# A change to a kernel

A Trainium2 kernel in raw Bass. Each change is traced through the code before it is run; then its result is given, and at the end why.

## The inputs

From the reference program:

~~~python
D_MODEL = 1024
BATCH = 1
SEQ = 256
DEPTH = 1
SSM_HEADS = 16
SSM_HEAD_DIM = 64
SSM_WIDTH = SSM_HEADS * SSM_HEAD_DIM
SSM_GROUPS = 2
SSM_STATE = 128
CONV_WIDTH = 4
CHUNK = 128
CONV_DIM = SSM_WIDTH + 2 * SSM_GROUPS * SSM_STATE
ATT_HEADS = 16
ATT_HEAD_DIM = 64
ATT_WIDTH = ATT_HEADS * ATT_HEAD_DIM
Q_BLOCK = 128
MIX_WIDTH = SSM_WIDTH + ATT_WIDTH
D_FF = 4 * D_MODEL
SPLITS = [SSM_WIDTH,
          SSM_WIDTH + CONV_DIM,
          SSM_WIDTH + CONV_DIM + SSM_HEADS,
          SSM_WIDTH + CONV_DIM + SSM_HEADS + ATT_WIDTH,
          SSM_WIDTH + CONV_DIM + SSM_HEADS + 2 * ATT_WIDTH,
          SSM_WIDTH + CONV_DIM + SSM_HEADS + 3 * ATT_WIDTH]
IN_COLS = SPLITS[-1] + ATT_HEADS
DEEPNORM_ALPHA = (2.0 * DEPTH) ** 0.25
DEEPNORM_BETA = (8.0 * DEPTH) ** -0.25
LN_EPS = 1e-5
RMS_EPS = 1e-5
DEPTH_2 = 2
N_MIXERS = 4
N_MEM = 256
EPS = 1e-6
NEG = -1e30
D_FF_2 = ((8 * D_MODEL // 3 + 255) // 256) * 256
POOL_WINDOWS = (2, 4, 8, 16)
NSA_HEADS = 16
def setup_inputs(seed=0):
    out = dict(first_inputs(seed))
    for name, value in second_inputs(seed + 1).items():
        if name != "x":
            out[name + "_2"] = value
    return out
def setup_inputs(seed=0):
    import zlib
    import numpy as np
    out = dict(_drawn_inputs(seed))
    spreads = {}
    factors = {'b_ada': 3.237,
     'conv_b': 8.0,
     'ssm_norm_w': 3.103,
     'attn_norm_w': 3.121,
     'ln1_b': 5.349,
     'ln2_b': 5.633,
     'ffn1_norm_2': 5.324,
     'mix_norm_2': 3.997,
     'xattn_norm_2': 8.0,
     'mem_norm_2': 8.0,
     'ffn2_norm_2': 6.377,
     'pool_b_2': 3.204,
     'nsa_cmp_pos_2': 2.68,
     'final_norm_2': 2.804}
    for name, (base, spread) in spreads.items():
        noise = np.random.default_rng([zlib.crc32(name.encode()), seed]).standard_normal(out[name].shape)
        drawn = base * np.exp(spread * noise) if base else spread * noise
        out[name] = __import__('jax').numpy.asarray(drawn.astype(out[name].dtype))
    for name, factor in factors.items():
        out[name] = (out[name] * factor).astype(out[name].dtype)
    return out
~~~

## The kernel

This version passes the check below. Parts that the changes do not touch are left out, as marked.

~~~python
from contextlib import ExitStack
import concourse.bass as bass
from concourse import mybir
F32 = mybir.dt.float32
F32R = mybir.dt.float32r
ACT = mybir.ActivationFunctionType
ALU = mybir.AluOpType
AX = mybir.AxisListType
P = 128
S = 256
D = 1024
KC = D // P
# ... lines 13 to 22 left out
RING = 4
SLOT = 2048
AHEAD = 2
NEG = -1e30
ALPHA = 2.0 ** 0.25
EPS1, EPS2 = 1e-5, 1e-6
# ... lines 29 to 40 left out
STAGES = (_XMEM(0) + [("dtf", 1, 256), ("xbc", 6, SLOT), ("z", 4, SLOT), ("q", 4, SLOT),
# ... lines 42 to 44 left out
          + _FFN(1, 1) + [("nq", 4, SLOT), ("nkc", 1, SLOT), ("nvs", 1, SLOT),
                          ("nvc", 1, SLOT), ("nvw", 1, SLOT), ("cmpk", 2, SLOT),
                          ("nks", 1, SLOT), ("ng", 1, 384), ("nkw", 1, SLOT),
                          ("cmpv", 2, SLOT), ("xk1c", 2, SLOT), ("xv1", 4, SLOT), ("no", 4, SLOT)] + _XATTN(1) + _FFN(1, 2))
MOD_SLOTS, MOD_FIRST, MOD_LATE = 24, 8, 20
_FAMILIES = {
    "att": ([("fox", 32), ("xa0", 8), ("nsw", 64), ("xa1", 8)],
            {k: None for k in ("qk", "l", "p", "tp", "pt", "pv")} | {"o": 4}),
    "res": ([("wout", 1), ("ln1", 1), ("ffout", 1), ("ln2", 1), ("f1out0", 1), ("pool", 1), ("xo0", 1),
             ("f2out0", 1), ("f1out1", 1), ("no", 1), ("xo1", 1), ("f2out1", 1)],
            {"hi": 8, "lo": 8, "sq": 8, "acc": 8, "mean": 1, "root": 1}),
    "norm": ([("wout", 1), ("ffout", 1)],
             {"xsum": 5, "shift": 1, "cent": 8, "sq8": 8, "qsum": 6, "s1": 1, "mu": 1, "s2": 1, "m": 2, "var": 1,
              "c2": 8, "dev": 1, "rt": 1, "rb": 1, "xn": 8, "ax": 1}),
    "ffn": ([("ffin", 16), ("f1in0", 22), ("f2in0", 22), ("f1in1", 22), ("f2in1", 22)],
# ... lines 60 to 68 stand in the diff
_ODD = {("wout", "hi"): 0, ("wout", "lo"): 0, ("wout", "sq"): 0,
        ("wout", "acc"): 0, ("wout", "mean"): 0, ("wout", "root"): 0,
        ("ffout", "acc"): 0, ("ffout", "mean"): 0, ("ffout", "root"): 0,
        ("ln1", "sq"): 0, ("ln1", "acc"): 0, ("ln1", "mean"): 0, ("ln1", "root"): 0,
        ("ffout", "hi"): 0, ("ffout", "lo"): 0, ("ffout", "sq"): 0, ("ffin", "sg"): 0,
        ("f2out1", "hi"): 0, ("f2out1", "lo"): 0,
# ... lines 75 to 85 left out
        self.name, self.slots, self.size, self.n0, self.j0 = name, slots, size, n0, j0
        self.source, self.first = _PIECES.get(name, (name, 0))
# ... lines 88 to 95 left out
def build(nc, w, xT_d, memT_d, par_d, rows_d, cond_d, out_d):
    st = plan()
# ... lines 98 to 101 left out
    with ctx:
        def sb(name, shape, dt=F32, stack=ctx):
# ... lines 104 to 106 left out
        with ExitStack() as a:
            raw = [sb(f"raw{b}", [P, SLOT], F32, a) for b in range(RING)]
        w_lo = [sb(f"w_lo{b}", [P, SLOT], F32R) for b in range(RING)]
        w_hi = [sb(f"w_hi{b}", [P, SLOT], F32R) for b in range(RING)]
        X = sb("X", [P, KC, S])
        sb("ahead_of_x", [P, 240])
        x_hi = sb("x_hi", [P, KC, S], F32R)
        x_lo = sb("x_lo", [P, KC, S], F32R)
        sb("behind_x", [P, 152])
        memN = sb("memN", [P, KC, S])
        par = sb("par", [P, NPAR])
        rows = sb("rows", [P, 64])
        ident = sb("ident", [P, P])
# ... lines 120 to 122 left out
        ones_d = sb("ones_d", [P, P])
        ones = sb("ones", [P, P])
        zero = sb("zero", [P, 1])
        early = sb("early", [P, 1])
        eps1 = sb("eps1", [P, 1])
        eps2 = sb("eps2", [P, 1])
# ... lines 129 to 133 left out
        RT = sb("RT", [P, 2])
# ... lines 135 to 192 left out
        mh = place("mh", [P, KC, S], F32R, 48)
        ml = place("ml", [P, KC, S], F32R, 56)
        V0 = place("V0", [P, 2, D], F32, 16)
# ... lines 196 to 203 left out
        V = place("V", [P, 2, D], F32, 48)
# ... lines 205 to 224 left out
        band = place("band", [P, 4, 3 * P], F32, 54)
# ... lines 226 to 228 left out
        G = [pb(f"G{b}") for b in range(2)]
# ... lines 230 to 236 left out
        def q(name):
            key = SHARED[name][0] if name in SHARED else name.replace(".", "_")
            if key not in sems:
                sems[key] = sem(key)
            return sems[key]
        def nth(name, count):
            return (SHARED[name][1] if name in SHARED else 0) + count
        s_load = [sem(f"s_load{b}") for b in range(RING)]
        s_hi = sem("s_hi")
        s_lo = sem("s_lo")
        s_mm = sem("s_mm")
        s_ev = [sem(f"s_ev{b}") for b in range(2)]
# ... lines 249 to 283 left out
        def pc(name, k=0):
            return par[:, COL[name] + k:COL[name] + k + 1]
# ... lines 286 to 294 left out
        def taken(eng, j, i=0, groups=4):
            eng.wait_ge(s_ev[j % 2], j // 2 + 1 + i * (groups // 2))
        def all_taken(eng, j):
            for back in (1, 2):
                taken(eng, j - back)
        def tiles2(bank):
# ... lines 301 to 315 stand in the diff
                    sp.wait_ge(s_mm, n - RING + 1 + i * RING)
                sp.dma_start(raw[n % RING][:, 0:s.size], w[s.source][s.first + slot + i * RING]).then_inc(s_load[n % RING], 16)
            for s in st.values():
                turns = s.slots // RING
                if s.name == "xo0":
                    sp.wait_ge(s_mm, st["f1out0"].n0 + 16)
                    sp.wait_ge(s_spill, 32)
                    sp.dma_start(Xk[:], mem_kv[0]).then_inc(s_back, 16)
                    sp.dma_start(Xv[:], mem_kv[1]).then_inc(s_back, 16)
                if turns >= 2:
                    with sp.Fori(0, turns) as i:
                        for slot in range(RING):
                            load(s, slot, i)
                for slot in range(turns * RING if turns >= 2 else 0, s.slots):
                    if s.n0 + slot:
                        load(s, slot)
                    if s.n0 + slot == 1:
                        sp.dma_start(rows[:], rows_d).then_inc(s_rows, 16)
                        sp.dma_start(cond[:], cond_d).then_inc(s_rows, 16)
                    if s.n0 + slot == 5:
                        sp.dma_start(X[:], xT_d).then_inc(s_in, 16)
                    if s.name == "xbc" and slot == 4:
                        sp.wait_ge(q("kT.done"), nth("kT.done", 1))
                        sp.dma_start(mem_kv[0], kT[:]).then_inc(s_spill, 16)
                        all_taken(sp, st["dtf"].j0)
                        sp.dma_start(mem_kv[1], V0[:]).then_inc(s_spill, 16)
            for ft in range(KC):
                sp.wait_ge(q("final"), ft + 1)
                sp.dma_start(out_d[:, ft, :], T8[:, ft, :]).then_inc(s_out, 16)
            sp.wait_ge(s_out, 16 * KC)
        @block.tensor
        def _(pe):
            mm = nc.tensor.matmul
            def mm3(out, l_hi, l_lo, r_hi, r_lo, start, stop):
                mm(out, l_hi, r_hi, start=start, stop=False)
                mm(out, l_hi, r_lo, start=False, stop=False)
                return mm(out, l_lo, r_hi, start=False, stop=stop)
            def slot_begins(s, slot, j, i, groups):
                pe.wait_ge(s_lo, s.n0 + slot + 1 + i * RING)
                if j is not None and j >= 2:
                    pe.wait_ge(s_ev[j % 2], j // 2 + i * (groups // 2))
            def gemm_a(s, slot, j, x_h, x_l, kn=KC, nf=2, k0=0, start=True, stop=True,
                       ready=None, i=0, groups=4, between=None, at=(1, 0), in_halves=None):
                n = s.n0 + slot
                slot_begins(s, slot, j if start else None, i, groups)
                wh = w_hi[n % RING][:, 0:kn * nf * P].rearrange("p (k f c) -> p k f c", k=kn, f=nf)
                wl = w_lo[n % RING][:, 0:kn * nf * P].rearrange("p (k f c) -> p k f c", k=kn, f=nf)
                by_input = [(f, k) for k in range(kn) for f in range(nf)]
                by_output = [(f, k) for f in range(nf) for k in range(kn)]
                for f, k in by_input if ready else by_output:
                    if ready and f == 0:
                        pe.wait_ge(q(ready), nth(ready, k + 1))
                    if between and (f, k) == at:
                        between()
                    if (f, k) == in_halves:
                        for c in range(0, S, P):
                            mm(G[j % 2][:, f * S + c:f * S + c + P], wh[:, k, f, :], x_h[:, k0 + k, c:c + P],
                               start=False, stop=False)
                        mm(G[j % 2][:, f * S:f * S + S], wh[:, k, f, :], x_l[:, k0 + k, :], start=False, stop=False)
                        last = mm(G[j % 2][:, f * S:f * S + S], wl[:, k, f, :], x_h[:, k0 + k, :], start=False, stop=False)
                        continue
                    last = mm3(G[j % 2][:, f * S:f * S + S], wh[:, k, f, :], wl[:, k, f, :],
                               x_h[:, k0 + k, :], x_l[:, k0 + k, :], start and k == 0 and not (ready and f),
                               stop and k == kn - 1 and not (ready and f < nf - 1))
                last.then_inc(s_mm, 1)
            def gemm_b(s, slot, j, x_h, x_l, width=256, ready=None, k0=0):
                n = s.n0 + slot
                slot_begins(s, slot, j, 0, 4)
                wh = w_hi[n % RING][:, 0:KC * width].rearrange("p (k c) -> p k c", k=KC)
                wl = w_lo[n % RING][:, 0:KC * width].rearrange("p (k c) -> p k c", k=KC)
                for t in range(2):
                    for k in range(KC):
                        if ready and t == 0:
                            pe.wait_ge(q(ready), nth(ready, k + 1))
                        tk = slice(t * P, t * P + P)
# ... lines 391 to 414 stand in the diff
                wl = w_lo[s.n0 % RING][:, 0:KC * width].rearrange("p (k c) -> p k c", k=KC)
                for k in range(KC):
                    if ready:
                        pe.wait_ge(q(ready), nth(ready, k + 1))
                    last = mm3(G[s.j0 % 2][0:width, 0:S], wh[:, k, :], wl[:, k, :], x_hi[:, k, :], x_lo[:, k, :],
                               k == 0, k == KC - 1)
                last.then_inc(s_mm, 1)
            def narrow_turned(name, width):
                bank = G[st[name].j0 % 2]
                pe.wait_ge(q(f"{name}.rt"), nth(f"{name}.rt", 1))
                for t in range(2):
                    last = nc.tensor.transpose(bank[:, S + t * width:S + (t + 1) * width],
                                               accq[0:width, t * P:(t + 1) * P], ident[0:width, 0:width])
                last.then_inc(q(f"{name}.rb"), 1)
            def share(attention_name, at_, x_h, x_l, ready=None):
# ... lines 430 to 440 left out
                wh = w_hi[n % RING][:, :].rearrange("p (k c) -> p k c", k=KC)
                wl = w_lo[n % RING][:, :].rearrange("p (k c) -> p k c", k=KC)
# ... lines 443 to 451 left out
                if part == steps - 1:
                    last.then_inc(s_mm, 1)
# ... lines 454 to 461 left out
            def shift(name, tiles):
                pe.wait_ge(q(name + ".xsum"), nth(name + ".xsum", tiles - 1))
                mm(L[0][:, 0:S], ones_d[:], acc[:], start=True, stop=True).then_inc(q(name + ".shift"), 1)
# ... lines 465 to 468 left out
            def filling(name, turn):
                s = st[name]
                wh = w_hi[s.n0 % RING][:, :].rearrange("p (k f c) -> p k f c", k=KC, f=2)
                wl = w_lo[s.n0 % RING][:, :].rearrange("p (k f c) -> p k f c", k=KC, f=2)
# ... lines 473 to 487 left out
            def moments(name, s, nf, tiles, fill, rest_of_fill):
# ... lines 489 to 496 left out
                for ft in (KC - 2, KC - 1):
                    taken(pe, s.j0 + ft // nf)
                    first, last = ft == KC - 2 and not rest, ft == KC - 1
# ... lines 500 to 560 left out
                        last.then_inc(q(name + ".pv"), 1)
                    if beside:
                        beside(step)
            pe.wait_ge(q("consts.set"), nth("consts.set", 1))
            wh = w_hi[0][:, :].rearrange("p (k f c) -> p k f c", k=KC, f=2)
# ... lines 566 to 575 stand in the diff
            last.then_inc(s_mm, 1)
            def memory_mean():
                pe.wait_ge(q("mem.acc"), 1)
                by_token(T[0], T8[:, 0, :], True, True).then_inc(q("mem.mean"), 1)
            def memory_factor():
                pe.wait_ge(q("mem.rt"), nth("mem.rt", 1))
                for t in range(2):
# ... lines 583 to 590 stand in the diff
                       between=(lambda: narrow_turned("dtf", 32)) if slot == 0 else None, at=(0, 6))
            def z_slot(slot):
                gemm_b(st["z"], slot, st["z"].j0 + slot, x_hi, x_lo)
            pe.wait_ge(q("ssm.conv"), 4)
            for g in range(2):
                last = nc.tensor.transpose(L[0][:, g * P:(g + 1) * P], XB[:, 8 + g, 0:P], ident[:])
            last.then_inc(q("ssm.bt"), 1)
            for cg in range(4):
                c, g = divmod(cg, 2)
# ... lines 600 to 658 left out
                    chunk_states()
                if v == 3:
                    from_states()
            for slot in range(4):
                gemm_a(st["q"], slot, st["q"].j0 + slot, x_hi, x_lo, between=(lambda: within_chunk(7)) if slot == 0 else None)
# ... lines 664 to 670 stand in the diff
                          start=True, stop=True)
            all_taken(pe, st["wouta"].j0)
            pe.wait_ge(q("fox.bias"), 32)
            attention("fox", H, HD, lambda t: P * (t + 1), qk_fox, lambda h, c: V[:, c, h * HD:(h + 1) * HD],
                      lambda step: share("fox", step, hid_hi, hid_lo, ready="ssmt.lo"))
            gemm_a(st["wouta"], 3, st["wouta"].j0 + 3, hid_hi, hid_lo)
            transposes("foxt", AO, lambda half: pe.wait_ge(q("foxt.y"), nth("foxt.y", 2)))
            s = st["woutb"]
            for slot in range(4):
                gemm_a(s, slot, s.j0 + slot, hid_hi, hid_lo, k0=8, ready="foxt.lo" if slot == 0 else None,
                       between=(lambda: shift("wout", 4)) if slot == 2 else None)
            moments("wout", s, 2, 4, filling("xk1a", 0), 2 * KC - 6)
            def gemm_pair(s, ready, inside):
                for step in range(KC + 1):
                    for slot in range(2):
# ... lines 686 to 694 left out
                        wh = w_hi[n % RING][:, :].rearrange("p (k f c) -> p k f c", k=KC, f=2)
                        wl = w_lo[n % RING][:, :].rearrange("p (k f c) -> p k f c", k=KC, f=2)
# ... lines 697 to 699 left out
                        if k == KC - 1:
                            last.then_inc(s_mm, 1)
# ... lines 702 to 778 left out
            wh = w_hi[s.n0 % RING][:, :].rearrange("p (g k c) -> p g k c", g=4, k=2)
            wl = w_lo[s.n0 % RING][:, :].rearrange("p (g k c) -> p g k c", g=4, k=2)
            for g in range(4):
# ... lines 782 to 787 left out
                for t in range(2):
                    for k in range(2):
                        tk = slice(t * P, t * P + P)
# ... lines 791 to 814 left out
            def compression(b, s):
                pe.wait_ge(q("nsa.bk"), b + 1)
                for slot in range(2):
                    n = s.n0 + slot
                    slot_begins(s, slot, s.j0 if slot == 0 else None, 0, 4)
                    wh = w_hi[n % RING][:, :].rearrange("p (k c) -> p k c", k=KC)
                    wl = w_lo[n % RING][:, :].rearrange("p (k c) -> p k c", k=KC)
# ... lines 822 to 850 left out
            def first_values(parts):
                s = st["xv1"]
                wh = w_hi[s.n0 % RING][:, :].rearrange("p (k c) -> p k c", k=KC)
                wl = w_lo[s.n0 % RING][:, :].rearrange("p (k c) -> p k c", k=KC)
# ... lines 855 to 891 left out
            pe.wait_ge(q("nsa.zero"), 2)
# ... lines 893 to 910 left out
        def _(act):
# ... lines 912 to 914 left out
            def split(s, slot, i=0):
                n = s.n0 + slot
                act.wait_ge(s_load[n % RING], 16 * (n // RING + 1) + 16 * i)
                act_(w_hi[n % RING][:, 0:s.size], raw[n % RING][:, 0:s.size], ACT.Copy).then_inc(s_hi, 1)
            def splits_to(k):
                while at[0] <= min(k, len(split_order) - 1):
                    split(*split_order[at[0]])
                    at[0] += 1
            def result(s, slot, i=0):
                act.wait_ge(s_mm, s.n0 + slot + 1 + i * RING)
            def slim_copy(name, width):
                s = st[name]
                result(s, 0)
                act_(accq[0:width, :], G[s.j0 % 2][0:width, 0:S], ACT.Copy).then_inc(q(f"{name}.rt"), 1)
            def root(name, bank, eps, event=".mean", count=1, out=Rs[:]):
                act.wait_ge(q(name + event), nth(name + event, count))
                act_(out, bank, ACT.Sqrt, bias=eps[:]).then_inc(q(name + ".root"), 1)
            def copies(s, outs, func=ACT.Copy, scale=1.0):
                for slot in range(s.slots):
# ... lines 934 to 947 stand in the diff
                    act_(junk, src[:, t, :], ACT.Square, accum_out=rtok[:, t:t + 1]).then_inc(q(name + ".ss"), 1)
                    act.wait_ge(q(name + ".ss"), nth(name + ".ss", t + 1))
                act_(rtoks[:], rtok[:], ACT.Sqrt, bias=eps1[:], scale=1.0 / D).then_inc(q(name + ".root"), 1)
            def features_hi(name, chunk0, gain=None):
                for b in range(4):
                    act.wait_ge(q(name + ".tr"), nth(name + ".tr", b + 1))
                    for f in range(2):
                        ft = 2 * b + f
                        act_(hid_hi[:, chunk0 + ft, :], turn_bank[b][:, f * S:(f + 1) * S], ACT.Copy,
                             scale=pc(gain, ft) if gain else 1.0).then_inc(q(name + ".hi"), 1)
            def beside(attention_name, u, out):
                turn, parts = quarters(attention_name, u, 0)
                for part in parts:
# ... lines 961 to 964 left out
                    if part == 0:
                        act.wait_ge(s_load[n % RING], 16 * (n // RING + 1))
                    last = act_(w_hi[n % RING][:, c], raw[n % RING][:, c], ACT.Copy)
                    if part == 3:
                        last.then_inc(s_hi, 1)
# ... lines 970 to 973 left out
            def take_mem(name, slot):
                j = st[name].j0 + slot
                result(st[name], slot)
                act_(mem_out(name, slot), tiles2(G[j % 2]), ACT.Copy).then_inc(s_ev[j % 2], 1)
# ... lines 978 to 988 left out
            def hi_and_squares(name, ft, gain, squares=True):
                if gain:
                    act_(x_hi[:, ft, :], X[:, ft, :], ACT.Copy, scale=pc(*gain(ft))).then_inc(q(name + ".hi"), 1)
# ... lines 992 to 1004 left out
            def ffn_in(s, before, width, chunks):
                def slot_(slot, i=0):
                    j = s.j0 + slot
                    if chunks == 2:
                        result(s, slot, i)
                        act_(sg[slot % 2][:, :], G[j % 2][:, :], ACT.Relu).then_inc(s_ev[j % 2], 1)
# ... lines 1011 to 1015 left out
                    act_(hid_hi[:, bass.ds(c0, chunks), :], hb[slot % 2][:, 0:width].rearrange("p (k c) -> p k c", k=chunks),
                         ACT.Copy).then_inc(q(s.name + ".hi"), 1)
                for slot in range(4):
                    splits_to(s.n0 + slot + AHEAD)
                    if slot == 0 and before:
                        root(before, L[0][:, 0:S], eps2)
# ... lines 1022 to 1025 left out
                with act.Fori(0, turns) as i:
                    for slot in range(4, 8):
                        split(s, slot + AHEAD, i)
                        slot_(slot, i)
                at[0] += turns * RING
# ... lines 1031 to 1061 stand in the diff
                    act.wait_ge(q("h0mod.done"), nth("h0mod.done", 1))
                    for ft in range(KC):
                        for dst in (x_hi, T8)[:2 - ft % 2]:
                            last_ = act_(dst[:, ft, :], X[:, ft, :], ACT.Identity, bias=mod[:, ft:ft + 1],
                                         scale=mod1[:, 8 + ft:9 + ft])
                        last_.then_inc(q("h0.hi"), 1)
# ... lines 1068 to 1071 left out
            def exps():
# ... lines 1073 to 1075 left out
                act_(tok["e"][:], tok["mag"][:], ACT.Exp, scale=-1.0).then_inc(q("ssm.exp"), 1)
                act_(negA[:], rows[:, 32:48], ACT.Exp).then_inc(q("ssm.exp"), 1)
            def z_silu(slot):
# ... lines 1079 to 1083 left out
                act_(Zs[:, :, slot * 256:(slot + 1) * 256], tiles2(G[(z.j0 + slot) % 2]), ACT.Silu)\
                    .then_inc(s_ev[(z.j0 + slot) % 2], 1)
            splits_to(st["dtf"].n0 + AHEAD)
            slim_copy("dtf", 32)
            act.wait_ge(q("pad.set"), nth("pad.set", 1))
            for slot in range(s.slots):
# ... lines 1090 to 1095 left out
                act_(CX[:, f0:f0 + 2, 3:3 + S], tiles2(G[(s.j0 + slot) % 2]), ACT.Copy)\
                    .then_inc(s_ev[(s.j0 + slot) % 2], 1)
# ... lines 1098 to 1106 left out
            act_(BT[:], L[0][:, 0:S].rearrange("p (g c) -> p g c", g=2), ACT.Copy).then_inc(q("ssm.bts"), 1)
            z_silu(0)
            for b in range(4):
# ... lines 1110 to 1113 left out
                act_(XsT[:, t, fh * 512:(fh + 1) * 512], T[b % 2][:, :], ACT.Copy).then_inc(q("ssm.xt"), 1)
# ... lines 1115 to 1120 left out
            act_(cum[:], L[1][0:H, P:3 * P], ACT.Copy).then_inc(q("fox.sum"), 1)
            last_z = Zs[:, :, 768:1024]
            for u in range(8):
# ... lines 1124 to 1127 left out
                if u == 1:
# ... lines 1129 to 1131 left out
                    act_(last_z, tiles2(G[(z.j0 + 3) % 2]), ACT.Copy).then_inc(s_ev[(z.j0 + 3) % 2], 1)
                if u == 5:
                    splits_to(st["q"].n0 + 2)
                if u == 3:
                    for g in range(2):
                        act.wait_ge(q("ssm.state"), g + 1)
                        act_(STt[:, g, :], G[g][:, :], ACT.Copy).then_inc(q("ssm.st"), 1)
# ... lines 1139 to 1145 left out
            act_(rtoks[:], rtok[:], ACT.Sqrt, bias=eps1[:], scale=1.0 / D).then_inc(q("ssmt.root"), 1)
            s = st["q"]
            for slot in range(4):
                splits_to(s.n0 + slot + AHEAD)
                result(s, slot)
                for half in range(2):
                    rows_ = slice(half * HD, half * HD + HD)
                    last = act_(qz[half][rows_, 2 * slot:2 * slot + 2, :], tiles2(G[(s.j0 + slot) % 2])[rows_],
                                ACT.Copy, scale=0.125)
                last.then_inc(s_ev[(s.j0 + slot) % 2], 1)
                if slot == 3:
                    features_hi("ssmt", 0, "ssm_w")
            s = st["k"]
            for slot in range(4):
                splits_to(s.n0 + slot + AHEAD)
                result(s, slot)
                for half in range(2):
# ... lines 1163 to 1174 stand in the diff
                if half or t:
                    act.wait_ge(q("fox.ss"), 2 * half + t)
                act_(Ot[0][:], AO[:, t, half * 512:(half + 1) * 512], ACT.Square,
                     accum_out=rhalf[:, 2 * half + t:2 * half + t + 1]).then_inc(q("fox.ss"), 1)
            def beside_fox(u):
# ... lines 1180 to 1184 left out
            act_(early[:], zero[:], ACT.Sqrt)
# ... lines 1186 to 1192 left out
            act_(AO[:, 0, :], AO[:, 0, :], ACT.Copy, scale=rtok[:, 0:1]).then_inc(q("foxt.y"), 1)
            splits_to(st["wouta"].n0 + 3 + AHEAD)
            features_hi("foxt", 8, "attn_w")
            act.wait_ge(q("memN.done"), nth("memN.done", 1))
            def memory_hi(turn, tiles):
                for ft in tiles:
                    for dst in (m1h[turn][:, ft, :], m1f[turn][:, ft, :]):
                        last = act_(dst, memN[:, ft, :], ACT.Copy, scale=pc("mem", 8 + ft))
                    last.then_inc(q("m1.hi"), 1)
            def layer_norm(name, s, after, nf, per, tiles, fill, turn):
                if name != "wout":
                    act.wait_ge(q("ln1.x"), 1)
                    act_(X[:], X[:], ACT.Copy, scale=ALPHA).then_inc(q(name + ".ax"), 1)
# ... lines 1206 to 1221 left out
                act_(dev[:, 2:4], dev[:, 2:4], ACT.Sqrt, bias=eps1[:]).then_inc(q(name + ".dev"), 1)
# ... lines 1223 to 1228 left out
                act_(k1[turn][:], tiles2(O[1]), ACT.Copy).then_inc(q("k1_ev"), 1)
            def after1(ft):
                if ft == 0:
                    act.wait_ge(q("ln1.mod"), 1)
                for dst in (x_hi, T8):
                    last = act_(dst[:, ft, :], X[:, ft, :], ACT.Identity, bias=ln_mod[:, 1, ft:ft + 1],
                                scale=ln_mod[:, 0, ft:ft + 1])
                last.then_inc(q("ln1.hi"), 1)
            def after2(ft):
                act_(x_hi[:, ft, :], X[:, ft, :], ACT.Identity, bias=lnf[:, 1, ft:ft + 1], scale=lnf[:, 0, ft:ft + 1])
                act_(X[:, ft, :], X[:, ft, :], ACT.Identity, bias=pc("ln2_b", ft), scale=pc("ln2_g", ft))\
                    .then_inc(q("ln2.hi"), 1)
# ... lines 1241 to 1268 left out
            for g in (0, 2):
                act.wait_ge(q("pmix.mm"), g + 1)
                for t in range(2):
                    last = act_(UT[:, t, g * S:(g + 1) * S], pool_bank[g][:, t * S:(t + 1) * S], ACT.Copy,
                                scale=RT[:, t:t + 1])
# ... lines 1274 to 1376 left out
        def _(dve):
# ... lines 1378 to 1414 left out
            def splits_to(k):
                while at[0] <= min(k, len(split_order) - 1):
                    split(*split_order[at[0]])
                    at[0] += 1
            def result(s, slot, i=0):
                dve.wait_ge(s_mm, s.n0 + slot + 1 + i * RING)
# ... lines 1421 to 1454 left out
            def attention(name, heads, hd, keys, masks, base, take, beside_=lambda step: None, factors=None):
                units = [(h, t) for h in range(heads) for t in range(2)]
                per = 512 // hd
                for step in range(len(units) + 3):
                    if step < len(units):
# ... lines 1460 to 1464 left out
                        v.tensor_tensor_reduce(out=Lm[step % 2][:, 0:nk], in0=L[step % 2][:, 0:nk], in1=masks(t),
                                               scale=-1.0, scalar=3e38, op0=ALU.add, op1=ALU.min,
# ... lines 1467 to 1478 left out
                    for t in range(2):
# ... lines 1480 to 1483 left out
                        if step > 2 and (step - t) % (2 * per) == 0:
# ... lines 1485 to 1488 left out
                            cols = slice(base + t * heads + half * per, base + t * heads + (half + 1) * per)
# ... lines 1490 to 1503 left out
            def residual(name, s, nf, per, factor, gain):
                def lo(ft):
                    dve.wait_ge(q(name + ".hi"), nth(name + ".hi", ft + 1))
                    v.scalar_tensor_tensor(x_lo[:, ft, :], X[:, ft, :], pc(*gain(ft)), x_hi[:, ft, :].bitcast(F32),
                                           ALU.mult, ALU.subtract).then_inc(q(name + ".lo"), 1)
                for g in range(KC // nf):
# ... lines 1510 to 1525 left out
                    last.then_inc(q("pmix.u") if s.name == "pool" else s_ev[j % 2], 1)
# ... lines 1527 to 1532 left out
            def ffn_in(s, before, width, chunks, lead=RING, beside_=None):
                def lo(slot, i=0):
                    dve.wait_ge(q(s.name + ".hi"), nth(s.name + ".hi", slot + 1 + i * RING))
# ... lines 1536 to 1540 left out
                def slot_(slot, split_ahead, i=0):
                    j = s.j0 + slot
                    if chunks == 1:
                        result(s, slot, i)
                        v.tensor_tensor(gu[slot % 2][:], tiles2(G[j % 2]), bc(R[:].unsqueeze(1), [P, 2, S]), ALU.mult)\
                            .then_inc(s_ev[j % 2], 1)
# ... lines 1547 to 1560 left out
                for slot in range(lead):
# ... lines 1562 to 1566 left out
                turns = (s.slots - AHEAD - lead) // RING
                with dve.Fori(0, turns) as i:
                    for slot in range(lead, lead + RING):
                        slot_(slot, lambda: split(s, slot + AHEAD, i), i)
                at[0] += turns * RING
                for slot in range(lead + RING * turns, s.slots):
# ... lines 1573 to 1593 stand in the diff
                                par[:, COL["pool_s"]:COL["pool_s"] + 8], ALU.mult))
            dve.wait_ge(q("cact"), 1)
            splits_to(AHEAD)
            for slot, count in enumerate((1, 2, 3, 4, 6, 8)):
                modulations_to(count)
                splits_to(slot + AHEAD)
                if slot == 1:
                    dve.wait_ge(q("mem.root"), 1)
                    v.reciprocal(RT[:], RTs[:]).then_inc(q("mem.rt"), 1)
# ... lines 1603 to 1606 left out
            for ft in range(KC):
# ... lines 1608 to 1610 left out
                dve.wait_ge(q("h0.hi"), ft + 1)
                v.tensor_tensor(x_lo[:, ft, :], T8[:, ft, :], x_hi[:, ft, :].bitcast(F32),
                                ALU.subtract).then_inc(q("h0.lo"), 1)
                if ft == 1:
                    splits_to(st["xbc"].n0)
            dve.wait_ge(q("mem.rb"), nth("mem.rb", 1))
# ... lines 1617 to 1625 left out
            v.tensor_tensor(tok["v"][:], G[s.j0 % 2][:, S:S + 64].rearrange("p (t c) -> p t c", t=2), t32(0), ALU.add)\
                .then_inc(s_ev[s.j0 % 2], 1)
# ... lines 1628 to 1644 left out
                own(v.scalar_tensor_tensor(tok["sp"][:], tok["v"][:], 0.0, tok["poly"][:], ALU.max, ALU.add))
                own(v.tensor_copy(dt_t[:], tok["sp"][:, :, 0:16]))
# ... lines 1647 to 1675 left out
            for u in range(9):
# ... lines 1677 to 1693 left out
                if u and u % 2 == 0:
                    c, g = divmod(u // 2 - 1, 2)
                    cols = slice(g * 512, (g + 1) * 512)
# ... lines 1697 to 1907 left out
                v.scalar_tensor_tensor(x_lo[:, ft, :], memN[:, ft, :], pc("mem", 8 + ft), x_hi[:, ft, :].bitcast(F32),
                                       ALU.mult, ALU.subtract).then_inc(q("mem1.lo"), 1)
            splits_to(st["xk1c"].n0 + 1)
            def gate_factors(half, t):
                branch, part = divmod(half, 2)
                g_ = gates[:, t, 24 * part + branch + 1:24 * part + 24:3]
# ... lines 1914 to 1959 left out
            v.reciprocal(RT[:], RTs[:]).then_inc(q("end.rt"), 1)
# ... lines 1961 to 1965 left out
        def _(pool):
            g_ = nc.gpsimd
# ... lines 1968 to 1971 left out
            def zeros(name, even, odd):
                if name == "fox":
                    pool.wait_ge(q("ssmt.tr"), 4)
                else:
                    pool.wait_ge(s_mm, st["f1out1"].n0 + 16)
                    pool.wait_ge(q("f1out1.acc"), nth("f1out1.acc", KC))
                own(g_.memset(even[HD:P], 0.0))
                own(g_.memset(odd[0:HD], 0.0))
                g_.nop().then_inc(q(name + ".zero"), 1)
            def load_modulation(k):
                w_, load = mod_buffer(k)
                if MOD_FIRST > k >= 4:
                    pool.wait_ge(q("ada"), k - 3)
# ... lines 1985 to 1991 stand in the diff
            select(ident[:], [[-1, P]], 1, ALU.not_equal, 1.0)
            select(U[:], [[1, P]], -1, ALU.is_ge, 0.0)
            select(SG[:, P:2 * P], [[-1, P]], 1, ALU.is_gt, 0.0)
            select(mask[:, P:2 * P], [[-1, P]], 1, ALU.is_ge, NEG)
# ... lines 1996 to 2000 left out
            own(g_.iota(icnt[:, 3, :], [[1, 16]], base=1, channel_multiplier=0, allow_small_or_imprecise_dtypes=True))
            for g in range(4):
                last = g_.tensor_scalar(icnt[:, g, :], icnt[:, 3, :], float(2 << g), None, ALU.min)
            own(last)
            g_.nop().then_inc(q("consts.set"), 1)
            for k in range(MOD_FIRST):
                pool.wait_ge(s_load[min(k, 2) + 1], 16)
# ... lines 2008 to 2010 left out
            g_.nop().then_inc(q("pad.set"), 1)
# ... lines 2012 to 2041 left out
            g_.tensor_copy(cond_late[:], cond[:]).then_inc(q("late.set"), 1)
# ... lines 2043 to 2053 left out
            def squares(name, tiles=KC):
                sums(name, T8, lambda ft: pool.wait_ge(q(name + ".sq"), nth(name + ".sq", ft + 1)), tiles)
            def moments(name, s, nf, tiles):
                def added(event, count, dst, src, first):
                    if first:
                        g_.tensor_copy(dst[:], src).then_inc(q(event), 1)
                    else:
                        pool.wait_ge(q(event), nth(event, count))
                        g_.tensor_tensor(dst[:], dst[:], src, ALU.add).then_inc(q(event), 1)
# ... lines 2063 to 2067 left out
            def memory_lo(turn):
                for ft in range(KC):
                    pool.wait_ge(q("m1.hi"), KC * turn + ft + 1)
                    g_.tensor_tensor(m1l[turn][:, ft, :], m1f[turn][:, ft, :], m1h[turn][:, ft, :].bitcast(F32), ALU.subtract)\
                        .then_inc(q("m1.lo"), 1)
            def memory_keys_out(turn, fill):
                pool.wait_ge(q("k1_ev"), turn + 1)
                g_.dma_start(mem_k1[turn], k1[turn][:]).then_inc(q("k1_out"), 16)
# ... lines 2076 to 2095 left out
            g_.nop().then_inc(q("band.set"), 1)
# ... lines 2097 to 2101 left out
            pool.wait_ge(s_mm, st["f1out1"].n0 + 16)
            pool.wait_ge(q("k1_out"), 32)
            for turn in range(2):
                g_.dma_start(Xk[:, 2 * turn:2 * turn + 2, :], mem_k1[turn]).then_inc(q("k1_back"), 16)
# ... lines 2106 to 2109 left out
            for k in range(8):
# ... lines 2111 to 2116 left out
                g_.tensor_tensor(view, view, Ot[t][:], ALU.add).then_inc(q("nsa.sum"), 1)
# ... lines 2118 to 2120 left out
def _cols(a):
    import numpy as np
    return np.ascontiguousarray(np.reshape(a, (-1, P)).T)
def _slots(a, cols):
    import numpy as np
# ... lines 2126 to 2136 stand in the diff
    return np.ascontiguousarray(np.transpose(a, (0, 2, 1, 3)).reshape(-1, P, 2 * D))
def _tiles(a, parts):
    import numpy as np
    k, n = a.shape
    a = np.reshape(a, (parts, k // P // parts, P, n // P, P))
    return np.ascontiguousarray(np.transpose(a, (3, 0, 2, 1, 4)).reshape(n // P * parts, P, -1))
def _pairs(a):
    import numpy as np
    k, n = a.shape
    a = np.reshape(a, (k // P, P, 2, n // 2 // P, P))
    return np.ascontiguousarray(np.transpose(a, (3, 1, 0, 2, 4)).reshape(n // 2 // P, P, -1))
def _features(a):
    import numpy as np
    return np.ascontiguousarray(np.transpose(np.reshape(a, (S, KC, P)), (2, 1, 0)))
def lay_out(x):
    import numpy as np
    g = lambda n: np.asarray(x[n])
    out = {}
    ada, w_in = g("w_ada")[0], g("w_in")[0]
    out["ada"] = _rows(ada)
    out["z"], out["xbc"] = _slots(w_in[:, :1024], 256), _slots(w_in[:, 1024:2560], 256)[[4, 5, 0, 1, 2, 3]]
# ... lines 2158 to 2164 stand in the diff
        for f in (1, 2):
# ... lines 2166 to 2172 stand in the diff
    nsa = g("nsa_w_in_2")[0]
    out["nq"] = _slots(nsa[:, :1024], 256)
    for k, name in enumerate(("nkc", "nvc", "nks", "nvs", "nkw", "nvw")):
        out[name] = _slots(nsa[:, 1024 + 256 * k:1280 + 256 * k], 256)
    out["ng"] = _slots(nsa[:, 2560:], 48)
    for k, name in enumerate(("cmpk", "cmpv")):
        w1 = g("nsa_cmp_w1_2")[0, k]
        out[name] = np.concatenate([_slots(w1[:D], 256), _slots(w1[D:], 256)])
    out["no"] = _slots(g("nsa_w_o_2")[0], 256)
    conv = g("conv_w")[0]
    w2 = np.reshape(g("nsa_cmp_w2_2")[0], (2, 2, P, HD))
# ... lines 2184 to 2200 left out
def kernel(**inputs):
# ... lines 2202 to 2204 left out
    streams, x, mem, par, rows, cond = lay_out(inputs)
# ... lines 2206 to 2209 left out
        return nc.dram_tensor(name, a.shape, F32, kind="ExternalInput").ap()
# ... lines 2211 to 2217 left out
~~~

## The check

Each version is built for the chip and then run in the instruction-level simulator with its race detector on. The run must end, and the outputs must be finite and agree with the reference within bounds. A version can fail by a data race, a semaphore race, a deadlock, NaN or inf, wrong values, a read of memory that it has not written, or a refusal by the build. The simulator fills memory that was never written with NaN and refuses most reads of bytes that still belong to an earlier tile.

## Change 1, to the kernel above

~~~diff
--- before.py
+++ after.py
@@ -60,9 +60,8 @@
             {k: None for k in ("sg", "h", "hi", "lo")}),
     "tok": ([("mem", 1), ("dtf", 1), ("ln2", 1), ("end", 1)], {"rt": 1, "rb": 1}),
     "start": ([("h0mod", 1), ("kT", 1), ("memN", 1)], {"done": 1}),
-    "first": ([("mem0", 8), ("w0", 3)], {"hi": None, "lo": None}),
-    "pool": ([("consts", 1), ("pad", 1), ("late", 1), ("band", 1)], {"set": 1}),
-    "tokens": ([("xv0", 2), ("v", 2)], {"bank": None}),
+    "first": ([("lead", 11)], {"hi": None, "lo": None}),
+    "pool": ([("zero", 1), ("consts", 1), ("pad", 1), ("late", 1), ("band", 1)], {"set": 1}),
     "mix": ([("ssmt", 1), ("foxt", 1), ("xa0t", 1), ("nsat", 1), ("xa1t", 1)],
             {"y": 1, "tr": 4, "hi": 8, "lo": 8}),
 }
@@ -301,15 +300,18 @@
             return bank[:, :].rearrange("p (f c) -> p f c", f=2)
         def h8(ap):
             return ap.rearrange("p (h d) -> p h d", h=8)
+        def lead_tile(k):
+            return nth("lead.hi", k + k // 2 + 1)
+        def lead_part(part):
+            return nth("lead.hi", 3 * part + 3)
         block = ctx.enter_context(nc.Block())
         @block.sync
         def _(sp):
             sp.dma_start(par[:], par_d).then_inc(s_par, 16)
             for half in range(2):
-                tiles = slice(half * KC // 2, (half + 1) * KC // 2)
+                tiles, cols = (slice(half * n // 2, (half + 1) * n // 2) for n in (KC, SLOT))
                 sp.dma_start(memN[:, tiles, :], memT_d[:, tiles, :]).then_inc(q(f"mem_in{half}"), 16)
-            sp.dma_start(raw[0][:, 0:SLOT // 2], w["xk0"][0][:, 0:SLOT // 2]).then_inc(q("w0.in"), 16)
-            sp.dma_start(raw[0][:, SLOT // 2:SLOT], w["xk0"][0][:, SLOT // 2:SLOT]).then_inc(s_load[0], 16)
+                sp.dma_start(raw[0][:, cols], w["xk0"][0][:, cols]).then_inc(s_load[0] if half else q("w0_in"), 16)
             def load(s, slot, i=0):
                 n = s.n0 + slot
                 if n >= RING:
@@ -391,24 +393,6 @@
                         last = mm3(G[j % 2][:, t * width:(t + 1) * width], x_h[:, k0 + k, tk], x_l[:, k0 + k, tk],
                                    wh[:, k, :], wl[:, k, :], k == 0, k == KC - 1)
                 last.then_inc(s_mm, 1)
-            def gemm_tokens(s, name, x_h, x_l):
-                for slot in range(4):
-                    half, part = divmod(slot, 2)
-                    n = s.n0 + slot
-                    pe.wait_ge(s_lo, n + 1)
-                    wh = w_hi[n % RING][:, :].rearrange("p (k c) -> p k c", k=KC // 2)
-                    wl = w_lo[n % RING][:, :].rearrange("p (k c) -> p k c", k=KC // 2)
-                    for t in range(2):
-                        j, tk = s.j0 + 2 * half + t, slice(t * P, t * P + P)
-                        if part == 0:
-                            taken(pe, j - 2)
-                        for k in range(KC // 2):
-                            kx = part * (KC // 2) + k
-                            last = mm3(G[j % 2][:, :], x_h[:, kx, tk], x_l[:, kx, tk], wh[:, k, :], wl[:, k, :],
-                                       kx == 0, kx == KC - 1)
-                        if part and t == 0:
-                            last.then_inc(q(name + ".bank"), 1)
-                    last.then_inc(s_mm, 1)
             def gemm_narrow(s, width, ready=None):
                 slot_begins(s, 0, s.j0, 0, 4)
                 wh = w_hi[s.n0 % RING][:, 0:KC * width].rearrange("p (k c) -> p k c", k=KC)
@@ -566,10 +550,10 @@
             wl = w_lo[0][:, :].rearrange("p (k f c) -> p k f c", k=KC, f=2)
             for k in range(KC):
                 if k < KC - 2:
-                    pe.wait_ge(q("w0.lo"), nth("w0.lo", k // 2 + 1))
+                    pe.wait_ge(q("lead.lo"), lead_part(k // 2))
                 else:
                     pe.wait_ge(s_lo, 1)
-                pe.wait_ge(q("mem0.lo"), k + 1)
+                    pe.wait_ge(q("lead.lo"), lead_tile(k))
                 for f in range(2):
                     last = mm3(G[0][:, f * S:f * S + S], wh[:, k, f, :], wl[:, k, f, :], mh[:, k, :], ml[:, k, :],
                                k == 0 and f == 0, k == KC - 1 and f == 1)
@@ -583,8 +567,9 @@
                     last = mm(O[0][:, t * P:(t + 1) * P], bc(RT[:, t:t + 1], [P, P]), ident[:], start=True, stop=True)
                 last.then_inc(q("mem.rb"), 1)
             for slot in range(1, 4):
-                gemm_a(st["xk0"], slot, st["xk0"].j0 + slot, mh, ml, between=(None, memory_mean, None, memory_factor)[slot])
-            gemm_tokens(st["xv0"], "xv0", mh, ml)
+                gemm_a(st["xk0"], slot, st["xk0"].j0 + slot, mh, ml, between=(None, None, memory_mean, memory_factor)[slot])
+            for slot in range(4):
+                gemm_b(st["xv0"], slot, st["xv0"].j0 + slot, mh, ml)
             gemm_narrow(st["dtf"], 32, ready="h0.lo")
             for slot in range(6):
                 gemm_a(st["xbc"], slot, st["xbc"].j0 + slot, x_hi, x_lo,
@@ -664,7 +649,8 @@
             transposes("ssmt", Y, lambda half: pe.wait_ge(q("ssmt.y"), nth("ssmt.y", 1)))
             for slot in range(4):
                 gemm_a(st["k"], slot, st["k"].j0 + slot, x_hi, x_lo)
-            gemm_tokens(st["v"], "v", x_hi, x_lo)
+            for slot in range(4):
+                gemm_b(st["v"], slot, st["v"].j0 + slot, x_hi, x_lo)
             def qk_fox(h, t, bank):
                 nk = P * (t + 1)
                 return mm(bank[:, 0:nk], qz[h % 2][:, h // 2, t * P:(t + 1) * P], kz[h % 2][:, h // 2, 0:nk],
@@ -934,14 +920,6 @@
                     splits_to(s.n0 + slot + AHEAD)
                     result(s, slot)
                     act_(outs(slot), tiles2(G[(s.j0 + slot) % 2]), func, scale=scale).then_inc(s_ev[(s.j0 + slot) % 2], 1)
-            def token_bank(s, name, slot, t, dst, scale=1.0):
-                half = slot // 2
-                j = s.j0 + 2 * half + t
-                if t == 0:
-                    act.wait_ge(q(name + ".bank"), nth(name + ".bank", half + 1))
-                else:
-                    result(s, slot)
-                act_(dst[:, t, half * 512:(half + 1) * 512], G[j % 2][:, :], ACT.Copy, scale=scale).then_inc(s_ev[j % 2], 1)
             def row_squares(name, src, junk):
                 act.wait_ge(q(name + ".in"), nth(name + ".in", 1))
                 for t in range(2):
@@ -1031,31 +1009,35 @@
                 for slot in range(4 + 4 * turns, s.slots):
                     splits_to(s.n0 + slot + AHEAD)
                     slot_(slot)
+            act.wait_ge(q("zero.set"), nth("zero.set", 1))
+            own(act_(early[:], zero[:], ACT.Copy))
             act.wait_ge(s_par, 16)
-            for ft in range(KC):
-                act.wait_ge(q(f"mem_in{ft // (KC // 2)}"), 16)
-                act_(mh[:, ft, :], memN[:, ft, :], ACT.Copy, scale=pc("mem", ft)).then_inc(q("mem0.hi"), 1)
             for part in range(4):
+                for ft in (2 * part, 2 * part + 1):
+                    act.wait_ge(q(f"mem_in{ft // (KC // 2)}"), 16)
+                    act_(mh[:, ft, :], memN[:, ft, :], ACT.Copy, scale=pc("mem", ft)).then_inc(q("lead.hi"), 1)
                 c = slice(part * SLOT // 4, (part + 1) * SLOT // 4)
-                act.wait_ge(*((q("w0.in"), 16) if part < 2 else (s_load[0], 16)))
-                act_(w_hi[0][:, c], raw[0][:, c], ACT.Copy).then_inc(q("w0.hi") if part < 3 else s_hi, 1)
+                act.wait_ge(*((q("w0_in"), 16) if part < 2 else (s_load[0], 16)))
+                act_(w_hi[0][:, c], raw[0][:, c], ACT.Copy).then_inc(q("lead.hi") if part < 3 else s_hi, 1)
             at[0] += 1
+            splits_to(1)
             act_(T8[:], memN[:], ACT.Square).then_inc(q("mem.sq"), 1)
-            splits_to(1)
+            splits_to(2)
             act.wait_ge(s_rows, 32)
             act_(cond[:], cond[:], ACT.Silu).then_inc(q("cact"), 1)
             act.wait_ge(q("consts.set"), nth("consts.set", 1))
             act_(early[:], zero[:], ACT.Sqrt)
-            splits_to(2)
             root("mem", T[0][:, 0:2], eps2, out=RTs[:])
             copies(st["xk0"], lambda k: kT[:, 2 * k:2 * k + 2, :])
             s = st["xv0"]
             act.wait_ge(q("mem.rt"), nth("mem.rt", 1))
             for slot in range(4):
                 splits_to(s.n0 + slot + AHEAD)
-                if slot % 2:
-                    for t in range(2):
-                        token_bank(s, "xv0", slot, t, V0, RT[:, t:t + 1])
+                result(s, slot)
+                for t in range(2):
+                    last = act_(V0[:, t, slot * 256:(slot + 1) * 256], G[(s.j0 + slot) % 2][:, t * S:(t + 1) * S],
+                                ACT.Copy, scale=RT[:, t:t + 1])
+                last.then_inc(s_ev[(s.j0 + slot) % 2], 1)
                 if slot == 2:
                     splits_to(st["xbc"].n0)
                     act.wait_ge(s_in, 16)
@@ -1163,12 +1145,7 @@
                     rows_ = slice(half * HD, half * HD + HD)
                     last = act_(kz[half][rows_, 2 * slot:2 * slot + 2, :], tiles2(G[(s.j0 + slot) % 2])[rows_], ACT.Copy)
                 last.then_inc(s_ev[(s.j0 + slot) % 2], 1)
-            s = st["v"]
-            for slot in range(4):
-                splits_to(s.n0 + slot + AHEAD)
-                if slot % 2:
-                    for t in range(2):
-                        token_bank(s, "v", slot, t, V)
+            copies(st["v"], lambda k: V[:, :, k * 256:(k + 1) * 256])
             act_(X[:], X[:], ACT.Copy, scale=ALPHA).then_inc(q("wout.ax"), 1)
             def half_squares(half, t):
                 act.wait_ge(q("fox.o"), nth("fox.o", 2 * half + t + 1))
@@ -1573,21 +1550,22 @@
                     slot_(slot, lambda: splits_to(s.n0 + slot + AHEAD))
                 lo(s.slots - 1)
             dve.wait_ge(s_par, 16)
-            for ft in range(KC):
-                dve.wait_ge(q("mem0.hi"), ft + 1)
-                v.scalar_tensor_tensor(ml[:, ft, :], memN[:, ft, :], pc("mem", ft), mh[:, ft, :].bitcast(F32),
-                                       ALU.mult, ALU.subtract).then_inc(q("mem0.lo"), 1)
             for part in range(4):
+                for ft in (2 * part, 2 * part + 1):
+                    dve.wait_ge(q("lead.hi"), lead_tile(ft))
+                    v.scalar_tensor_tensor(ml[:, ft, :], memN[:, ft, :], pc("mem", ft), mh[:, ft, :].bitcast(F32),
+                                           ALU.mult, ALU.subtract).then_inc(q("lead.lo"), 1)
                 c = slice(part * SLOT // 4, (part + 1) * SLOT // 4)
-                dve.wait_ge(*((q("w0.hi"), nth("w0.hi", part + 1)) if part < 3 else (s_hi, 1)))
+                dve.wait_ge(*((q("lead.hi"), lead_part(part)) if part < 3 else (s_hi, 1)))
                 v.tensor_tensor(w_lo[0][:, c], raw[0][:, c], w_hi[0][:, c].bitcast(F32), ALU.subtract)\
-                    .then_inc(q("w0.lo") if part < 3 else s_lo, 1)
+                    .then_inc(q("lead.lo") if part < 3 else s_lo, 1)
             at[0] += 1
+            splits_to(1)
             dve.wait_ge(q("mem.sq"), 1)
             for half in (4, 2):
                 own(v.tensor_tensor(T8[:, 0:half, :], T8[:, 0:half, :], T8[:, half:2 * half, :], ALU.add))
             v.tensor_tensor(T8[:, 0, :], T8[:, 0, :], T8[:, 1, :], ALU.add).then_inc(q("mem.acc"), 1)
-            splits_to(1)
+            splits_to(2)
             dve.wait_ge(q("consts.set"), nth("consts.set", 1))
             own(v.reciprocal(icnt[:], icnt[:]))
             own(v.tensor_tensor(pool_bs[:], par[:, COL["pool_b"]:COL["pool_b"] + 8],
@@ -1985,7 +1963,8 @@
                 if k >= MOD_FIRST + 2 and k not in (MOD_LATE, MOD_LATE + 1):
                     pool.wait_ge(q("ada"), k - 1)
                 g_.dma_start(w_[:], w["ada"][k]).then_inc(q(f"ada_load{load[0]}"), 16)
-            for t_, x_ in ((ones_d, 1.0 / D), (ones, 1.0), (zero, 0.0), (eps1, EPS1), (eps2, EPS2), (ident, 0.0),
+            g_.memset(zero[:], 0.0).then_inc(q("zero.set"), 1)
+            for t_, x_ in ((ones_d, 1.0 / D), (ones, 1.0), (eps1, EPS1), (eps2, EPS2), (ident, 0.0),
                            (U, 1.0), (SG, 1.0), (mask, 0.0), (vis, 1.0), (own_rows, 1.0), (cmask, 0.0), (KD, 0.0)):
                 last = g_.memset(t_[:], x_)
             own(last)
@@ -2126,11 +2105,6 @@
     k, n = a.shape
     a = np.reshape(a, (k // P, P, n // cols, cols))
     return np.ascontiguousarray(np.transpose(a, (2, 1, 0, 3)).reshape(n // cols, P, -1))
-def _wide(a):
-    import numpy as np
-    k, n = a.shape
-    a = np.reshape(a, (2, k // (2 * P), P, n // 512, 512))
-    return np.ascontiguousarray(np.transpose(a, (3, 0, 2, 1, 4)).reshape(n // 256, P, -1))
 def _rows(a):
     import numpy as np
     a = np.reshape(a.T, (a.shape[1] // (2 * P), 2, P, D))
@@ -2158,7 +2132,6 @@
     out["dtf"] = _slots(np.concatenate([w_in[:, 2560:2576], w_in[:, 5648:5664]], 1), 32)
     for k, name in enumerate("qkv"):
         out[name] = _slots(w_in[:, 2576 + 1024 * k:3600 + 1024 * k], 256)
-    out["v"] = _wide(w_in[:, 4624:5648])
     out["wouta"], out["woutb"] = _slots(g("w_out")[0][:D], 256), _slots(g("w_out")[0][D:], 256)
     out["ffin"], out["ffout"] = _slots(g("w_ff_in")[0], 256), _tiles(g("w_ff_out")[0], 2)
     for l in range(2):
@@ -2166,7 +2139,7 @@
             out[f"f{f}in{l}"] = _pairs(g(f"ffn{f}_w_in_2")[l])
             out[f"f{f}out{l}"] = _tiles(g(f"ffn{f}_w_out_2")[l], 2)
         kv = g("xattn_w_kv_2")[l]
-        out[f"xk{l}"], out[f"xv{l}"] = _slots(kv[:, :1024], 256), (_slots(kv[:, 1024:], 256), _wide(kv[:, 1024:]))[l == 0]
+        out[f"xk{l}"], out[f"xv{l}"] = _slots(kv[:, :1024], 256), _slots(kv[:, 1024:], 256)
         out[f"xq{l}"], out[f"xo{l}"] = _slots(g("xattn_w_q_2")[l], 256), _slots(g("xattn_w_o_2")[l], 256)
     pool = np.reshape(g("pool_w_2")[0], (4, 2, P, 256))
     out["pool"] = np.ascontiguousarray(np.transpose(pool, (2, 0, 1, 3)).reshape(1, P, -1))
~~~

### Trace

1. Hunks in order.
- Tables: the steps "mem0" and "w0" of family "first" and the family "tokens" go. "lead" (11) enters "first", and "zero" enters "pool" ahead of "consts".
- New helpers `lead_tile` and `lead_part`.
- SP: the two halves of memN and of raw[0] are interleaved; the name `w0.in` becomes `w0_in`.
- PE: `gemm_tokens` is removed. The opening xk0 product on G[0] waits on `lead.lo`. `memory_mean` moves from slot 1 to slot 2 of xk0. xv0 and v use `gemm_b`.
- ACT: `token_bank` is removed. There is a new read of `zero` into `early`; tile and weight splits are interleaved; splits 1 and 2 come earlier; V0 and V are evacuated per slot.
- DVE: the same interleave, with earlier `splits_to(1)` and `splits_to(2)`.
- Pool: `zero` gets its own memset with `zero.set`.
- Host: `_wide` is removed; xv0 and v use `_slots`.

2. Counts of `lead.hi`. ACT does tiles 2p and 2p+1, then weight part p. Part 0 gives tile 0 = 1, tile 1 = 2, weight = 3. Part 1 gives 4, 5, 6. Part 3 gives tiles 6 and 7 at 10 and 11, and its weight goes to `s_hi`. `lead_tile(k)` = k + k//2 + 1 gives 1, 2, 4, 5, 7, 8, 10, 11. `lead_part` gives 3, 6, 9. The total is 11, matching `("lead", 11)`. DVE increments `lead.lo` in the same pattern, so the helper's use of the "lead.hi" offset (0, first in its family) serves both. The counts agree.

3. PE's opening loop. At k = 0 it waits for `lead.lo` >= 3, which covers ml tiles 0 and 1 and w_lo columns 0:512. One k spans 2 × 128 = 256 columns, so part 0 is exactly k = 0 and 1. At k = 4 the wait is for 9, covering tiles 4 and 5 and columns 1024:1536. At k = 6 and 7 it waits for `s_lo` >= 1 and `lead.lo` >= 10 and 11. Each lo follows its hi on DVE's waits, so mh and w_hi are written too. This closes on `pe.wait_ge(q("lead.lo"), lead_part(k // 2))`.

4. SP. `half*n//2` gives tiles 0:4 and 4:8, and columns 0:1024 and 1024:2048. The first raw half raises `w0_in` and the second raises `s_load[0]`. ACT parts 0 and 1 wait for the former, parts 2 and 3 for the latter. `q` maps dots to underscores, so the key is the same as before. Reuse of raw[0] at n = 4 waits for `s_mm` >= 1, which follows the last lo. No fault here.

5. `zero`. Pool's memset increments `zero.set`, and ACT waits on it before reading. `consts.set` becomes count 2 through `nth`, and its nop comes after `own(last)`. ACT's `own` is defined, if anywhere, in left-out lines; the verdict does not rest on it.

6. Earlier splits. ACT's split(1) waits for `s_load[1]` >= 16 and split(2) for `s_load[2]` >= 16. SP loads n = 1 and 2 with no `s_mm` wait, since n < RING. DVE's `splits_to(1)` precedes its wait on `mem.sq`, and ACT performs split 1 before the Square, so neither blocks the other. DVE's `splits_to(2)` needs ACT's split 2, which precedes `cact`. No cycle arises here. After this, `s_lo` can reach 3.

7. Moving `memory_mean`. `(None, None, memory_mean, memory_factor)[slot]` puts it in slot 2. Does anything slot 2 waits for depend on `mem.mean`? `gemm_a` begins with `slot_begins(s, slot, j if start else None, i, groups)`, and `between()` runs only later, at (f, k) = (1, 0).
The opening product uses slot n = 0 and bank G[0], and `_XMEM(0)` stands first in STAGES, so xk0 has j0 = 0. Slot 1 has j = 1, and `if j is not None and j >= 2` skips the bank wait. Slot 2 has j = 2, so PE executes `pe.wait_ge(s_ev[j % 2], j // 2 + ...)`, that is `s_ev[0]` >= 1.

8. Who raises `s_ev[0]` to 1? It is the evacuation of xk0 slot 0 from G[0], in ACT's `copies(st["xk0"], lambda k: kT[...])`, whose `act_` ends in `.then_inc(s_ev[(s.j0 + slot) % 2], 1)`. ACT's order in the new code is the sqrt of `early`, then `root("mem", T[0][:, 0:2], eps2, out=RTs[:])`, then `copies(...)`. `root` starts with `act.wait_ge(q(name + event), nth(name + event, count))`, which is `mem.mean` >= 1. The only printed increment of `mem.mean` is in `memory_mean`, on PE.

9. Running it by hand. PE finishes slot 0 (`s_mm` = 1) and slot 1 (`s_mm` = 2), then waits in slot 2 for `s_ev[0]` >= 1 with the count at 0. ACT finishes split 2, `cact` and the sqrt of `early`, then waits for `mem.mean` >= 1 with the count at 0. `mem.mean` comes from PE inside slot 2, behind PE's wait. `s_ev[0]` comes from ACT behind `root`. Each engine's waits are executed in program order, so neither can pass.
Before the change `memory_mean` ran in slot 1, where j = 1 has no bank wait, which let `root` finish ahead of the copies.

10. Could another engine raise `s_ev[0]`? DVE at that point waits for `mem.root`, itself ACT's result, in its modulation loop at `if slot == 1`. Its printed `s_ev` increments belong to dtf and later stages. An increment before slot 0's evacuation would hand G[0] over unread, so none can be meant to serve here. The cycle has no other exit. SP also stalls: n = 6 needs `s_mm` >= 3.

11. Remaining places. xv0 with `gemm_b` writes G columns t*256:(t+1)*256. `start` at t = 1 clears the bank's bits, not its data, as the Trainium skill's PSUM page says, and the t = 0 group is already complete. V0 is taken from `t * S` with S = 256, and `_slots(..., 256)` matches the (k c) view. Four slots still make four bank turns, one `s_ev` increment each. `copies` for v maps f to the token half through `tiles2`, which agrees with V[:, :, k*256:(k+1)*256]. No `.bank` wait survives in printed code. These places are consistent.

12. Weighing. The cycle of steps 7 to 9 holds on every schedule and is met near the start, before any output. No earlier data race or wrong value was found. The forecast is a hang: PE in xk0 slot 2 on `s_ev[0]`, ACT in `root("mem")` on `mem.mean`.

Verdict before the run: it deadlocks (chance of passing: 3 in 100).

### Result

The version deadlocked.

~~~text
DeadlockException: Deadlock detected!
simulate(): machine quiescent with 60 timeline(s) still parked — deadlock:
  core 0 I-10581: parked on SemWait { wait: SyncWait { sync_type: semaphore, id: 123, ant_name: Some("mem_mean"), wait_mode: sem_ge_imm, wait_value: Some(1), wait_reg: None }, receive_overhead_ns: 8 }
  core 0 I-12623: parked on SemWait { wait: SyncWait { sync_type: semaphore, id: 104, ant_name: Some("s_hi"), wait_mode: sem_ge_imm, wait_value: Some(4), wait_reg: None }, receive_overhead_ns: 7 }
[cut]
~~~

## Trying a fix

Steps 7 to 9 found this fault. I-10581, parked on `mem_mean` for 1, is ACT's `root("mem")`; I-12623, on `s_hi` for 4, is likely DVE's split 3 behind it. The message is cut before PE's wait. The mean must precede slot 2's bank wait.

~~~diff
--- before.py
+++ after.py
@@ -568,5 +568,5 @@
                 last.then_inc(q("mem.rb"), 1)
             for slot in range(1, 4):
-                gemm_a(st["xk0"], slot, st["xk0"].j0 + slot, mh, ml, between=(None, None, memory_mean, memory_factor)[slot])
+                gemm_a(st["xk0"], slot, st["xk0"].j0 + slot, mh, ml, between=(None, memory_mean, None, memory_factor)[slot])
             for slot in range(4):
                 gemm_b(st["xv0"], slot, st["xv0"].j0 + slot, mh, ml)
~~~

Slot 1 has no bank wait, and `mem.acc` needs only split 1 and the Square, so `root` can pass and `copies` raises `s_ev[0]` for slot 2. ACT then makes split 3, which lets DVE reach `mem.rt` for `memory_factor` in slot 3. The deadlock hid everything later: the per-slot writes of V0 begin one slot earlier and could meet an older use of those bytes in left-out placements. That risk is modest. Chance of passing: 84 in 100.

The patched version passed the check.

The run confirms that the cycle is gone and that the earlier V0 writes meet no fault here; the patched version was not run on a chip. The patch cures the fault and gives up the move of `memory_mean` to slot 2. "must precede" is too strong: `root` could instead follow ACT's slot 0 copy. "needs only" leaves out DVE's own additions, from `for half in (4, 2)` on.

## Why change 1 failed

The deciding rule is in the code: a wait must not precede, on its engine, the work that its own signal depends on. Before the change `memory_mean` ran in slot 1, where the guard `j >= 2` skips the bank wait. A chip would hang too (not run): the Trainium skill's page on debugging hangs lists unsatisfiable semaphore waits as a cause.

The trace in hindsight. Steps 7 to 9 decided it. Step 10 is false in "DVE at that point waits for `mem.root`": at slot 1 `splits_to(slot + AHEAD)` comes first and asks for split 3, so DVE likely never reaches the `mem.root` wait. The conclusion stands, since split 3 also lies behind `root`. j0 = 0 for xk0 rested on the left-out `_XMEM`; the opening product on G[0] and the result agree with it. The patched version settles that steps 2 to 6 and 11 hide no fault that this check meets.

To carry over. When work is moved into a later slot's `between` callback, check the waits that `slot_begins` places ahead of it. If one of those waits is for a bank that is freed by an engine that first waits for that callback's signal, the two engines block each other.
